# A change to a kernel

A Trainium2 kernel in raw Bass. Each change is traced through the code before it is run; then its result is given, and at the end why.

## The inputs

From the reference program:

~~~python
D_MODEL = 1024
BATCH = 1
SEQ = 512
DEPTH = 2
N_MIXERS = 3
D_FF = 2816
LN_EPS = 1e-5
ALPHA = (2 * DEPTH) ** 0.25
BETA = (8 * DEPTH) ** -0.25
GRID_W = 64
NA_HEADS = 16
NA_HEAD_DIM = D_MODEL // NA_HEADS
NA_ROWS = 8
NA_COLS = 16
NA_QB = 16
HGRN_HEAD_DIM = 128
HGRN_HEADS = D_MODEL // HGRN_HEAD_DIM
HGRN_CHUNK = 64
S5_GROUP_CH = 16
S5_STATE = 64
S5_GROUPS = D_MODEL // S5_GROUP_CH
S5_GROUP_BLOCK = 16
N_NA_LAYERS = (DEPTH + N_MIXERS - 1) // N_MIXERS
N_HGRN_LAYERS = (DEPTH + N_MIXERS - 2) // N_MIXERS
N_S5_LAYERS = (DEPTH + N_MIXERS - 3) // N_MIXERS
kernel_name = 'hybrid_na_hgrn2_s5_macaron_deepnorm_encoder'
_drawn_inputs = setup_inputs
def setup_inputs(seed: int = 0) -> dict:
    key = jax.random.key(seed)
    ks = jax.random.split(key, 24)
    d = D_MODEL
    def nrm(k, shape, s):
        return jax.random.normal(k, shape, jnp.float32) * s
    s5_shape = (N_S5_LAYERS, 2, S5_GROUPS, S5_STATE)
    n_idx = jnp.arange(S5_STATE, dtype=jnp.float32)
    return {
        'x': nrm(ks[0], (BATCH, SEQ, d), 1.0),
        'c': nrm(ks[1], (BATCH, d), 1.0),
        'ada_w': nrm(ks[2], (DEPTH, d, 9 * d), d ** -0.5),
        'ada_b': nrm(ks[3], (DEPTH, 9 * d), 0.01),
        'ln_g': 1.0 + nrm(ks[4], (DEPTH, 3, d), 0.01),
        'ln_b': nrm(ks[5], (DEPTH, 3, d), 0.01),
        'ffn_w_in': nrm(ks[6], (DEPTH, 2, d, 2 * D_FF), d ** -0.5),
        'ffn_w_out': nrm(ks[7], (DEPTH, 2, D_FF, d), BETA * D_FF ** -0.5),
        'na_w_qkv': nrm(ks[8], (N_NA_LAYERS, d, 3 * d), d ** -0.5),
        'na_rpb': nrm(ks[9], (N_NA_LAYERS, NA_HEADS, 2 * NA_ROWS - 1, 2 * NA_COLS - 1), 0.1),
        'na_w_out': nrm(ks[10], (N_NA_LAYERS, d, d), BETA * d ** -0.5),
        'hgrn_w_in': nrm(ks[11], (N_HGRN_LAYERS, d, 5 * d), d ** -0.5),
        'hgrn_lb_logits': nrm(ks[12], (2, DEPTH, d), 0.1),
        'hgrn_norm_g': 1.0 + nrm(ks[13], (N_HGRN_LAYERS, d), 0.01),
        'hgrn_w_out': nrm(ks[14], (N_HGRN_LAYERS, d, d), BETA * d ** -0.5),
        's5_a_re': -0.5 + nrm(ks[15], s5_shape, 0.01),
        's5_a_im': math.pi * n_idx + nrm(ks[16], s5_shape, 0.01),
        's5_log_dt': jax.random.uniform(ks[17], (N_S5_LAYERS, 2, S5_GROUPS), jnp.float32, math.log(1e-3), math.log(1e-1)),
        's5_b_re': nrm(ks[18], (N_S5_LAYERS, S5_GROUPS, S5_STATE, S5_GROUP_CH), (2 * S5_GROUP_CH) ** -0.5),
        's5_b_im': nrm(ks[19], (N_S5_LAYERS, S5_GROUPS, S5_STATE, S5_GROUP_CH), (2 * S5_GROUP_CH) ** -0.5),
        's5_c_re': nrm(ks[20], (N_S5_LAYERS, S5_GROUPS, S5_GROUP_CH, S5_STATE), S5_STATE ** -0.5),
        's5_c_im': nrm(ks[21], (N_S5_LAYERS, S5_GROUPS, S5_GROUP_CH, S5_STATE), S5_STATE ** -0.5),
        's5_d': nrm(ks[22], (N_S5_LAYERS, d), 1.0),
        's5_w_out': nrm(ks[23], (N_S5_LAYERS, d, 2 * d), BETA * d ** -0.5),
    }
def setup_inputs(seed=0):
    import zlib
    import numpy as np
    out = dict(_drawn_inputs(seed))
    spreads = {}
    factors = {'ada_b': 7.337, 'na_rpb': 8.0, 'hgrn_lb_logits': 8.0, 'hgrn_norm_g': 8.0}
    for name, (base, spread) in spreads.items():
        noise = np.random.default_rng([zlib.crc32(name.encode()), seed]).standard_normal(out[name].shape)
        drawn = base * np.exp(spread * noise) if base else spread * noise
        out[name] = jnp.asarray(drawn.astype(out[name].dtype))
    for name, factor in factors.items():
        out[name] = (out[name] * factor).astype(out[name].dtype)
    return out
~~~

## The kernel

This version passes the check below. Parts that the changes do not touch are left out, as marked.

~~~python
from contextlib import ExitStack
import concourse.bass as bass
from concourse import mybir
class Phase:
    def __init__(self, kind, iters, body, kt, ffn=None, layer=None, sub=None, half=None, tile0=0, mixer=None, last=False,
                 per_tile=1, ln=None):
        self.kind, self.iters, self.body, self.kt = kind, iters, body, kt
        self.ffn, self.layer, self.sub, self.half, self.tile0 = ffn, layer, sub, half, tile0
        self.mixer, self.last, self.per_tile, self.ln = mixer, last, per_tile, ln
        self.ada = None
class AdaRide:
    def __init__(self, n, ride0, layer, half0, start=0):
        self.n, self.ride0, self.layer, self.half0, self.start = n, ride0, layer, half0, start
P = 128
# ... lines 15 to 21 left out
T = 512
D = 1024
KT = D // P
F = 2816
FT = F // P
LAYERS = 2
# ... lines 28 to 46 left out
HG_BANK = [0, 1, 2, 0, 1]
MIX_OUT_BANK = [[0, 1, 2, 4], [5, 0, 1, 2]]
CH = 64
NCH = T // CH
# ... lines 51 to 59 left out
HM = D // 2
# ... lines 61 to 70 left out
class Semaphores:
    def __init__(self, sem):
# ... lines 73 to 105 left out
        self.vec_done = sem("vec_done")
        self.silu_c = sem("silu_c")
        self.lb_act = sem("lb_act")
        self.cols = sem("cols")
        self.x_loaded = [sem(f"x_loaded{h}") for h in range(2)]
        self.xt_mm = sem("xt_mm")
        self.xt_done = sem("xt_done")
        self.ada_step = sem("ada_step")
        self.acc_out_ready = sem("acc_out_ready")
        self.ada_reduced = sem("ada_reduced")
        self.rows_copied = sem("rows_copied")
        self.rows_turned = sem("rows_turned")
        self.mods_taken = sem("mods_taken")
        self.fin_in = sem("fin_in")
        self.fin_mm = sem("fin_mm")
        self.shift_done = sem("shift_done")
        self.fin_centred = sem("fin_centred")
        self.fin_scaled = sem("fin_scaled")
        self.fin_ready = [sem(f"fin_ready{h}") for h in range(8)]
        self.out_done = sem("out_done")
        self.tab_zero = sem("tab_zero")
        self.tab_init = sem("tab_init")
        self.tab_in = sem("tab_in")
        self.bias_done = sem("bias_done")
        self.mask_done = sem("mask_done")
        self.q_ready = sem("q_ready")
        self.k_ready = sem("k_ready")
        self.v_ready = sem("v_ready")
        self.vkey_mm = sem("vkey_mm")
        self.vkey_ready = sem("vkey_ready")
        self.s_mm = sem("s_mm")
        self.bias_add = sem("bias_add")
        self.neg_done = sem("neg_done")
        self.exp_done = sem("exp_done")
        self.inv_done = sem("inv_done")
        self.p_ready = sem("p_ready")
        self.pt_mm = sem("pt_mm")
        self.pt_ready0 = sem("pt_ready0")
        self.pt_ready1 = sem("pt_ready1")
        self.pv_mm = sem("pv_mm")
        self.o_copied = sem("o_copied")
        self.o_hi_done = sem("o_hi_done")
        self.o_ready = sem("o_ready")
        self.ev_done = sem("ev_done")
        self.qs_done = sem("qs_done")
        self.gs_done = sem("gs_done")
        self.vtok_mm = sem("vtok_mm")
        self.vtok_ready = sem("vtok_ready")
        self.f_done = sem("f_done")
        self.k1_done = sem("k1_done")
        self.lg_done = sem("lg_done")
        self.cum_done = sem("cum_done")
        self.dd_done = sem("dd_done")
        self.e1_done = sem("e1_done")
        self.e2_done = sem("e2_done")
        self.gs1_done = sem("gs1_done")
        self.gs2_done = sem("gs2_done")
# ... lines 163 to 169 stand in the diff
        self.kkt_mm = sem("kkt_mm")
        self.kkt_ready = sem("kkt_ready")
        self.pp_mm = sem("pp_mm")
        self.st_done = sem("st_done")
        self.inter_mm = sem("inter_mm")
        self.osq_done = sem("osq_done")
        self.ms_mm = sem("ms_mm")
        self.lnv_done = sem("lnv_done")
        self.hrstd_done = sem("hrstd_done")
        self.n1_done = sem("n1_done")
        self.n2_done = sem("n2_done")
        self.hhi_done = sem("hhi_done")
        self.ho_ready = sem("ho_ready")
        self.hconst = sem("hconst")
        self.am_zero = sem("am_zero")
        self.w_loaded = [sem(f"w_loaded{s}") for s in range(5)]
        self.boot_loaded = [sem(f"boot_loaded{s}") for s in range(8)]
        self.ada_loaded = [sem(f"ada_loaded{s}") for s in range(4)]
        self.tab_loaded = [sem(f"tab_loaded{s}") for s in range(2)]
def plan_phases():
    phases = []
    def add(**k):
        phases.append(Phase(**k))
    for ffn in range(4):
        layer, sub = ffn // 2, ffn % 2
        for half, pairs in enumerate(HALF_PAIRS):
            add(kind="in", ffn=ffn, layer=layer, sub=sub, half=half, iters=pairs // 2, body=4, kt=KT, tile0=half * HALF_PAIRS[0])
            add(kind="out", ffn=ffn, layer=layer, sub=sub, half=half, iters=KT // 2, body=4, kt=pairs // 2, tile0=half * HALF_PAIRS[0],
                last=half == 1, per_tile=2, ln=[0, 2, 3, 5][ffn])
        if ffn == 0:
            add(kind="na", iters=NA_HEADS // 2, body=3, kt=KT)
            add(kind="out", ffn=None, mixer="na", iters=KT // 4, body=4, kt=KT, last=True, per_tile=1, ln=1)
        if ffn == 2:
            add(kind="hg", iters=HEADS, body=5, kt=KT)
            add(kind="out", ffn=None, mixer="hg", iters=KT // 4, body=4, kt=KT, last=True, per_tile=1, ln=4)
    half, ride = [4, 0], 0
    for m, (n, layer, start) in enumerate(((0, 0, 1), (1, 0, 0), (2, 0, 0), (6, 1, 1), (7, 1, 0), (8, 1, 0), (11, 1, 0))):
        phases[n].ada = AdaRide(m, ride - start, layer, half[layer] - start, start)
        half[layer] += phases[n].iters - start
        ride += phases[n].iters - start
    assert half == [2 * MODS, 2 * MODS]
    unit = pair = otile = stat = 0
    uses, last_user = [0] * 5, [None] * 5
    for n, ph in enumerate(phases):
        ph.n = n
        ph.u0, ph.p0, ph.y0, ph.t0 = unit, pair, otile, stat
        ph.uses, ph.last_user = list(uses), list(last_user)
        for s in range(ph.body):
            uses[s] += ph.iters
            last_user[s] = unit + (ph.iters - 1) * ph.body + s
        unit += ph.iters * ph.body
        if ph.kind == "in":
            pair += 2 * ph.iters
        if ph.kind == "out":
            otile += KT
            if ph.last:
                stat += KT - 1
    phases[-1].units = unit
    return phases
def build(nc, x_in, c_in, ada_w, ada_b, ln_g, ln_b, ffn_w_in, ffn_w_out, na_w_qkv, na_rpb, na_w_out,
# ... lines 230 to 232 left out
    with ctx:
        def sb(name, shape, dt=F32, where=ctx):
            return where.enter_context(nc.sbuf_tensor(name, shape, dt))
# ... lines 236 to 271 left out
            vrow = sb("vrow", [P, 3, P], where=reg)
        reg = ExitStack()
        with reg:
            g_hi = sb("g_hi", [P, HALF_PAIRS[0], T], F32R, where=reg)
            g_lo = sb("g_lo", [P, HALF_PAIRS[0], T], F32R, where=reg)
            s_tmp = [sb(f"s_tmp{i}", [P, T], where=reg) for i in range(2)]
            g32 = [sb(f"g32_{i}", [P, T], where=reg) for i in range(2)]
            ada_raw = [sb(f"ada_raw{i}", [P, 2, HM], where=reg) for i in range(4)]
            acc = sb("acc", [P, D], where=reg)
            acc_out = sb("acc_out", [P, D], where=reg)
            mod_rows = sb("mod_rows", [P, MAX_RIDES * P], where=reg)
        reg = ExitStack()
        with reg:
            ona_hi = sb("ona_hi", [P, KT, T], F32R, where=reg)
            ona_lo = sb("ona_lo", [P, KT, T], F32R, where=reg)
            q_sb = sb("q_sb", [P, GRID, ROWS], where=reg)
            k_sb = sb("k_sb", [P, ROWS, GRID], where=reg)
            v_win = sb("v_win", [P, CB, ROWS, KW], where=reg)
            v_key = sb("v_key", [P, CB * 2, P], where=reg)
            tab = [sb(f"tab{i}", [P, ROWS, TAB_C], where=reg) for i in range(2)]
            bias = [sb(f"bias{i}", [P, 3, KEYS], where=reg) for i in range(2)]
            p_sb = [sb(f"p_sb{i}", [P, CB, KEYS], where=reg) for i in range(2)]
            p_key = [sb(f"p_key{i}", [P, CB * 2, P], where=reg) for i in range(2)]
            mask = sb("mask", [P, 3, ROWS, KW], where=reg)
            gate = sb("gate", [P, 2], where=reg)
            p_max = [sb(f"p_max{i}", [P, CB], where=reg) for i in range(2)]
            p_neg = [sb(f"p_neg{i}", [P, CB], where=reg) for i in range(2)]
            p_sum = [sb(f"p_sum{i}", [P, CB], where=reg) for i in range(2)]
            p_inv = [sb(f"p_inv{i}", [P, CB], where=reg) for i in range(2)]
        reg = ExitStack()
        with reg:
            ohg_hi = sb("ohg_hi", [P, KT, T], F32R, where=reg)
            ohg_lo = sb("ohg_lo", [P, KT, T], F32R, where=reg)
            raw.append(sb("raw4", [P, KT, P], where=reg))
            w_hi.append(sb("w_hi4", [P, KT, P], F32R, where=reg))
            w_lo.append(sb("w_lo4", [P, KT, P], F32R, where=reg))
            q_raw = sb("q_raw", [P, T], where=reg)
            q_sig = sb("q_sig", [P, T], where=reg)
            v_raw = sb("v_raw", [P, T], where=reg)
            f_sig = [sb(f"f_sig{d}", [P, T], where=reg) for d in range(2)]
            gt_raw = sb("gt_raw", [P, T], where=reg)
            gt_sig = sb("gt_sig", [P, T], where=reg)
            gt = sb("gt", [P, T], where=reg)
            osq = sb("osq", [P, T], where=reg)
            hold = sb("hold", [P, 2], where=reg)
            kk = [zt[0], zt[1]]
            lg = [sb(f"lg{d}", [P, T], where=reg) for d in range(2)]
            cum = [sb(f"cum{d}", [P, T], where=reg) for d in range(2)]
            e1 = [sb(f"e1_{d}", [P, T], where=reg) for d in range(2)]
            am = [sb(f"am{d}", [P, T], where=reg) for d in range(2)]
            st = [sb(f"st{d}", [P, NCH - 1, P], where=reg) for d in range(2)]
            gam = [sb(f"gam{d}", [P, NCH], where=reg) for d in range(2)]
            gam_t = [sb(f"gam_t{d}", [P, NCH], where=reg) for d in range(2)]
            keep = [sb(f"keep{d}", [P, T], BF16, where=reg) for d in range(2)]
            tri = [sb(f"tri{d}", [P, P], U8, where=reg) for d in range(2)]
            tri_f = sb("tri_f", [P, P], where=reg)
            v_tok = h32[0]
# ... lines 329 to 337 stand in the diff
            return g32[h % 2][:]
        def out_half(h):
            return x_tok[:, h // 2, (h % 2) * HM:(h % 2 + 1) * HM]
        table = nc.dram_tensor("bias_rows", [NA_HEADS, RPB_R + 1, TAB_C], F32)
        ps = ctx.enter_context(nc.psum_tensor("ps", [P, 8, 512], F32))
        flat = ps[:].rearrange("p b n -> p (b n)")
        S = Semaphores(lambda name: ctx.enter_context(nc.semaphore(name)))
        block = ctx.enter_context(nc.Block())
        win = ffn_w_in.rearrange("l s (k p) n -> l s p k n", p=P)
        wqkv = na_w_qkv.rearrange("l (k p) n -> l p k n", p=P)
        wna = na_w_out.rearrange("l (k p) n -> l p k n", p=P)
        whg = hgrn_w_in.rearrange("l (k p) (c n) -> l p k c n", p=P, n=D)
        whgo = hgrn_w_out.rearrange("l (k p) n -> l p k n", p=P)
        wout = ffn_w_out.rearrange("l s (k p) n -> l s p k n", p=P)
        ada = ada_w.rearrange("l (k p) n -> l k p n", p=P)
        def unit_of(ph, i, s):
            return ph.u0 + ph.body * i + s
        def source(ph, i, s):
            if ph.kind == "in":
                col = (ph.tile0 + s // 2) * P + (F if s % 2 else 0)
                return win[ph.layer, ph.sub, :, :, bass.ds(i * (2 * P) + col, P)]
            if ph.kind == "na":
                return wqkv[0, :, :, bass.ds(i * P + s * D, P)]
            if ph.kind == "hg":
                return whg[0, :, :, HG_COL[s], bass.ds(i * P if HG_COL[s] else i * 2 * HD, P)]
            if ph.ffn is None:
                w = wna if ph.mixer == "na" else whgo
                return w[0, :, :, bass.ds(i * (4 * P) + s * P, P)]
            k0 = ph.tile0 + (s % 2) * ph.kt
            return wout[ph.layer, ph.sub, :, k0:k0 + ph.kt, bass.ds(i * (2 * P) + (s // 2) * P, P)]
        def slot_free(eng, sem, ph, i, s):
            if isinstance(i, int) and i == 0:
                if ph.last_user[s] is not None:
                    eng.wait_ge(sem, ph.last_user[s] + 1)
            else:
                eng.wait_ge(sem, unit_of(ph, i, s) - ph.body + 1)
        def lot(ph, i, s):
            return i * 16 + 16 * (ph.uses[s] + 1)
        def drive(eng, convert, finish, end, after, ride=None, tail=None, gather=None):
            for n, ph in enumerate(phases):
                def steps(i):
                    for s in range(ph.body):
                        convert(ph, i, s)
                        finish(ph, i - 1, s)
                        if ride is not None and ph.ada is not None:
                            if s == 2:
                                gather(ph, i - 1)
                            ride(ph, i, s)
                    end(ph, i - 1)
                first = 1
                if ph.kind in PIPELINED:
                    steps(1)
                    steps(2)
                    first = 3
                if ph.ada is not None and ph.ada.start == 1:
                    steps(1)
# ... lines 394 to 422 left out
        def _(sp):
# ... lines 424 to 444 left out
            def boot_load(q, row):
                k0, k1 = BOOT_K0[q], BOOT_K0[q + 1]
                src = ada[0, row, :, 0:2 * D].rearrange("p (m c) -> p m c", m=2)[:, :, k0 * P:k1 * P]
                if q == 0:
                    b, dst = row, boot[row][:]
                else:
                    b = (q - 1) * 4 + row // 2
                    dst = boot[b][:, (row % 2) * HM:(row % 2 + 1) * HM]
                    if row == 0 and q == 1:
                        sp.wait_ge(S.ada_step, 4)
                    elif row == 0:
                        sp.wait_ge(S.acc_out_ready, 1)
                sp.dma_start(dst.rearrange("p (m c) -> p m c", m=2), src).then_inc(S.boot_loaded[b], 16)
            def x_load(h):
                c = slice(h * HM, (h + 1) * HM)
# ... lines 460 to 463 left out
            for row in range(4):
                boot_load(0, row)
# ... lines 466 to 470 left out
            for row in range(4, 8):
                boot_load(0, row)
# ... lines 473 to 475 left out
            for row in range(8):
                boot_load(1, row)
            load(phases[0], 0, 2)
            load(phases[0], 0, 3)
            for row in range(8):
                boot_load(2, row)
# ... lines 482 to 507 left out
            for h in range(2):
                for dst, src in ((last_gain(h), ln_g), (last_shift(h), ln_b)):
                    row = src[LAYERS - 1, 2:3, h * HM:(h + 1) * HM]
                    sp.dma_start(dst, row.to_broadcast([P, HM])).then_inc(S.fin_in, 16)
# ... lines 512 to 516 left out
        def _(act):
# ... lines 518 to 559 left out
            def hgrn_step(ph, i, s):
                later = not (isinstance(i, int) and i == 0)
                bank = ps[:, HG_BANK[s], :]
                if s in (0, 1):
# ... lines 564 to 566 left out
                    nc.scalar.activation(f_sig[s][:], bank, ACT.Sigmoid).then_inc(S.ev_done, 1)
# ... lines 568 to 571 left out
                if s == 2:
# ... lines 573 to 576 left out
                    nc.scalar.activation(v_raw[:], bank, ACT.Copy).then_inc(S.ev_done, 1)
                    for d in range(2):
# ... lines 579 to 582 left out
                        nc.scalar.activation(e1[d][:], lg[d][:], ACT.Exp).then_inc(S.e1_done, 1)
                        nc.scalar.activation(lg[d][:], lg[d][:], ACT.Exp, scale=-1.0).then_inc(S.e2_done, 1)
                if s == 3:
# ... lines 586 to 590 left out
                    nc.scalar.activation(q_raw[:], bank, ACT.Copy)
                    nc.scalar.activation(q_sig[:], bank, ACT.Sigmoid).then_inc(S.ev_done, 1)
# ... lines 593 to 596 left out
                if s == 4:
# ... lines 598 to 600 left out
                    nc.scalar.activation(gt_raw[:], bank, ACT.Copy)
                    nc.scalar.activation(gt_sig[:], bank, ACT.Sigmoid).then_inc(S.ev_done, 1)
                    for d in range(2):
                        n = i * 2 + d
                        act.wait_ge(S.gs2_done, n + 1)
                        if later:
                            act.wait_ge(S.st_done, (n - 1) * (NCH - 1))
                        lo = 1 - d
                        nc.scalar.activation(gam[d][:, lo:lo + NCH - 1], gam_t[d][:, lo:lo + NCH - 1], ACT.Exp).then_inc(S.gam_done, 1)
                    if later:
                        root(i - 1, i + 1)
            def log_f(i, d):
                act.wait_ge(S.f_done, i * 2 + d + 1)
                nc.scalar.activation(lg[d][:], f_sig[d][:], ACT.Ln).then_inc(S.lg_done, 1)
# ... lines 615 to 719 left out
        def _(dve):
            count = {"cols": 0}
            def col(ins):
# ... lines 723 to 729 left out
            def finish(ph, i, s):
# ... lines 731 to 740 left out
                if ph.kind == "out" and s % ph.per_tile == ph.per_tile - 1:
# ... lines 742 to 745 left out
                    bank = MIX_OUT_BANK[i][s] if ph.mixer is not None else 4 + j % 2
                    xo = x[:, bass.ds(tile, 1)]
                    if not ph.last:
                        if ph.ln > 0:
                            dve.wait_ge(S.x_ready, KT * ph.ln)
                        nc.vector.scalar_tensor_tensor(out=xo, in0=ps[:, bank, :], scalar=m[:, bass.ds(tile, 1)], in1=xo,
                                                       op0=ALU.mult, op1=ALU.add).then_inc(S.y_read, 1)
                    else:
# ... lines 754 to 757 left out
                        nc.vector.scalar_tensor_tensor(out=xo, in0=ps[:, bank, :], scalar=m[:, bass.ds(tile, 1)],
# ... lines 759 to 808 left out
                dve.wait_ge(S.bias_add, head + 1)
                nc.vector.tensor_scalar(p_neg[hp][:], p_max[hp][:], -1.0, None, ALU.mult).then_inc(S.neg_done, 1)
            def probabilities(j, hp):
                head = j * 2 + hp
                dve.wait_ge(S.exp_done, head + 1)
                nc.vector.reciprocal(p_inv[hp][:], p_sum[hp][:]).then_inc(S.inv_done, 1)
                dve.wait_ge(S.inv_done, head + 1)
                for cb in range(CB):
                    ins = nc.vector.tensor_scalar(p_sb[hp][:, cb], p_sb[hp][:, cb], p_inv[hp][:, cb:cb + 1], None, ALU.mult)
                ins.then_inc(S.p_ready, 1)
            def attended(j):
                dve.wait_ge(S.pv_mm, j * 2 + 2)
                nc.vector.tensor_copy(zt[0][:].rearrange("p (r c) -> p c r", r=ROWS),
                                      ps[:, 7, ::-1].rearrange("p (c r) -> p c r", r=ROWS)).then_inc(S.o_copied, 1)
                dve.wait_ge(S.o_copied, j + 1)
                nc.vector.tensor_scalar(ona_hi[:, bass.ds(j, 1)], zt[0][:], 1.0, None, ALU.mult).then_inc(S.o_hi_done, 1)
                dve.wait_ge(S.o_hi_done, j + 1)
                nc.vector.tensor_tensor(ona_lo[:, bass.ds(j, 1)], zt[0][:], ona_hi[:, bass.ds(j, 1)].bitcast(F32),
                                        ALU.subtract).then_inc(S.o_ready, 1)
            def attend_0(j):
                probabilities(j, 0)
                if not (isinstance(j, int) and j == 0):
                    attended(j - 1)
            def attend_1(j):
                probabilities(j, 1)
                dve.wait_ge(S.pt_mm, j * 2 + 1)
                nc.vector.tensor_copy(p_key[0][:].rearrange("p a b -> p (a b)"),
                                      ps[:, 5:7, :].rearrange("p a b -> p (a b)")).then_inc(S.pt_ready0, 1)
            def end(ph, i):
                if ph.kind == "na" and isinstance(i, int) and i == ph.iters - 1:
                    attend_0(i)
                    attend_1(i)
                    attended(i)
                if ph.kind == "hg" and isinstance(i, int) and i == ph.iters - 1:
                    masked(i, 0)
                    masked(i, 1)
                    states(i, 0)
                    states(i, 1)
                    normed(i)
            def hgrn_step(i, s):
                later = not (isinstance(i, int) and i == 0)
                if s in (0, 1):
                    if later:
                        masked(i - 1, s)
                    forget(i, s)
                if s == 1:
                    if later:
                        states(i - 1, 0)
                    decay(i, 0)
                if s == 2:
                    decay(i, 1)
                    if later:
                        states(i - 1, 1)
                if s == 3:
                    for d in range(2):
                        n = i * 2 + d
# ... lines 865 to 873 stand in the diff
                        dve.wait_ge(S.e1_done, n + 1)
                        nc.vector.tensor_tensor(e1[d][:], q_raw[:], e1[d][:], ALU.mult).then_inc(S.qq_done, 1)
                if s == 4 and later:
                    normed(i - 1)
            def forget(i, d):
                n = i * 2 + d
                dve.wait_ge(S.ev_done, i * 5 + d + 1)
                nc.vector.tensor_scalar(f_sig[d][:], f_sig[d][:], lb1[:, d, bass.ds(i, 1)], lb[:, d, bass.ds(i, 1)],
                                        ALU.mult, ALU.add).then_inc(S.f_done, 1)
                dve.wait_ge(S.f_done, n + 1)
                if not (isinstance(i, int) and i == 0):
                    dve.wait_ge(S.kkt_mm, n - 1)
                nc.vector.tensor_scalar(kk[d][:], f_sig[d][:], -1.0, 1.0, ALU.mult, ALU.add).then_inc(S.k1_done, 1)
            def decay(i, d):
                n = i * 2 + d
                step = 1 - 2 * d
                dve.wait_ge(S.am_zero, 3)
                dve.wait_ge(S.lg_done, n + 1)
                nc.vector.tensor_tensor_scan(out=cum[d][:, ::step], data0=keep[d][:, ::step], data1=lg[d][:, ::step],
                                             initial=0.0, op0=ALU.mult, op1=ALU.add).then_inc(S.cum_done, 1)
                dve.wait_ge(S.cum_done, n + 1)
                b = cum[d][:].rearrange("p (c t) -> p c t", t=CH)
                ref = CH // 2 - d
                last = (CH - 1) * (1 - d)
                nc.vector.tensor_tensor(lg[d][:].rearrange("p (c t) -> p c t", t=CH), b,
                                        b[:, :, ref:ref + 1].to_broadcast([P, NCH, CH]), ALU.subtract).then_inc(S.dd_done, 1)
                lo = 1 - d
                fro = d
                nxt = b[:, lo:lo + NCH - 1, ref:ref + 1].rearrange("p a b -> p (a b)")
                end_ = b[:, fro:fro + NCH - 1, last:last + 1].rearrange("p a b -> p (a b)")
                mine = b[:, fro:fro + NCH - 1, ref:ref + 1].rearrange("p a b -> p (a b)")
                g = gam_t[d][:, lo:lo + NCH - 1]
                if not (isinstance(i, int) and i == 0):
                    dve.wait_ge(S.gam_done, n - 1)
                nc.vector.tensor_tensor(g, end_, mine, ALU.subtract).then_inc(S.gs1_done, 1)
                dve.wait_ge(S.gs1_done, n + 1)
                nc.vector.tensor_tensor(g, g, nxt, ALU.add).then_inc(S.gs2_done, 1)
            def masked(j, d):
                n = j * 2 + d
                dve.wait_ge(S.am_zero, 3)
                dve.wait_ge(S.a_mm, n + 1)
                if not (isinstance(j, int) and j == 0):
                    dve.wait_ge(S.inter_mm, j * 2)
                nc.vector.memset(hold[:, d:d + 1], 0.0)
                nc.vector.copy_predicated(am[d][:].rearrange("p (a b) -> p a b", b=P),
                                          tri[d][:].rearrange("p (a b) -> p a b", a=1).to_broadcast([P, T // P, P]),
                                          ps[:, product_bank(j, d), :].rearrange("p (a b) -> p a b", b=P)).then_inc(S.am_ready, 1)
            def states(j, d):
                n = j * 2 + d
                dve.wait_ge(S.pp_mm, n + 1)
                dve.wait_ge(S.gam_done, n + 1)
                order = list(range(NCH))[::1 - 2 * d]
                for m, ch in enumerate(order[:-1]):
                    new = ps[:, 5 + ch % 2, (ch // 2) * P:(ch // 2 + 1) * P]
                    if m == 0:
                        nc.vector.tensor_copy(st[d][:, m], new).then_inc(S.st_done, 1)
                    else:
                        dve.wait_ge(S.st_done, n * (NCH - 1) + m)
                        nc.vector.scalar_tensor_tensor(out=st[d][:, m], in0=st[d][:, m - 1], scalar=gam[d][:, ch:ch + 1],
# ... lines 933 to 945 left out
            def ada_steps(slot, steps, k, w, row, last, arrived, width=HM):
                dve.wait_ge(*arrived)
                if k == 0:
                    if not (isinstance(slot, int) and slot == 0):
                        dve.wait_ge(S.acc_out_ready, slot)
                    nc.vector.tensor_scalar(acc[:, 0:width], w, c_silu[:, row:row + 1], None, ALU.mult).then_inc(S.ada_step, 1)
                    return
                dve.wait_ge(S.ada_step, steps + k)
                if k < last:
                    nc.vector.scalar_tensor_tensor(out=acc[:, 0:width], in0=w, scalar=c_silu[:, row:row + 1], in1=acc[:, 0:width],
# ... lines 956 to 959 left out
                nc.vector.scalar_tensor_tensor(out=acc_out[:, 0:width], in0=w, scalar=c_silu[:, row:row + 1], in1=acc[:, 0:width],
# ... lines 961 to 966 left out
            def boot_steps(q, rows):
                for k in rows:
                    if q == 0:
                        w, width, arrived = boot[k][:], D, (S.boot_loaded[k], 16)
                    else:
                        b = (q - 1) * 4 + k // 2
                        w, width, arrived = boot[b][:, (k % 2) * HM:(k % 2 + 1) * HM], HM, (S.boot_loaded[b], 48)
                    ada_steps(q, BOOT_BASE[q], k, w, k, BOOT_DVE[q] - 1, arrived, width)
# ... lines 975 to 989 left out
            def boot_columns(q):
                c = slice(BOOT_K0[q], BOOT_K0[q + 1])
                dve.wait_ge(S.ada_reduced, q + 1)
                col(nc.vector.tensor_tensor(mods[:, 0, 0:2, c], ps[:, 7, 0:2 * KT].rearrange("p (m k) -> p m k", k=KT)[:, :, c],
                                            vec[:, 0, 0:2 * KT].rearrange("p (m k) -> p m k", k=KT)[:, :, c], ALU.add))
                col(nc.vector.tensor_scalar(A[:, 0, c], mods[:, 0, 1, c], 1.0, 1.0 / ALPHA, ALU.add, ALU.mult))
                nc.vector.tensor_copy(B[:, 0, c], mods[:, 0, 0, c]).then_inc(S.norm_done, BOOT_K0[q + 1] - BOOT_K0[q])
            def columns(n, layer, sub):
# ... lines 998 to 1002 left out
                col(nc.vector.tensor_scalar(t, sc, 1.0, None, ALU.add))
                col(nc.vector.tensor_tensor(A[:, n], g, t, ALU.mult))
                col(nc.vector.tensor_tensor(t, b, t, ALU.mult))
                col(nc.vector.tensor_tensor(B[:, n], t, sh, ALU.add))
            def scale(n, layer, sub):
                col(nc.vector.tensor_scalar(M[:, n], mods[:, layer, 3 * sub + 2], 1.0 if sub == 1 else 0.5, None, ALU.mult))
# ... lines 1009 to 1097 left out
            for dr in range(2):
# ... lines 1099 to 1101 left out
                col(nc.vector.tensor_tensor(mx, l0, l1, ALU.max))
                col(nc.vector.tensor_tensor(small[:, 0, dr * KT:(dr + 1) * KT], l0, mx, ALU.subtract))
                lb_in = nc.vector.tensor_tensor(small[:, 1, dr * KT:(dr + 1) * KT], l1, mx, ALU.subtract)
                if dr == 0:
                    col(lb_in)
# ... lines 1107 to 1115 left out
            col(nc.vector.tensor_tensor(small[:, 2], small[:, 0], small[:, 1], ALU.add))
            col(nc.vector.reciprocal(small[:, 3], small[:, 2]))
            col(nc.vector.tensor_tensor(lb[:].rearrange("p a b -> p (a b)"), small[:, 1], small[:, 3], ALU.mult))
            col(nc.vector.tensor_scalar(lb1[:], lb[:], -1.0, 1.0, ALU.mult, ALU.add))
# ... lines 1120 to 1135 left out
            col(nc.vector.tensor_scalar(AG[:], vec[:, 0, 72:120].rearrange("p (a b) -> p a b", b=KT), ALPHA, None, ALU.mult))
            col(nc.vector.tensor_scalar(AB[:], vec[:, 1, 72:120].rearrange("p (a b) -> p a b", b=KT), ALPHA, None, ALU.mult))
            col(nc.vector.tensor_copy(AG[:, NLN - 1], vec[:, 0, 112:120]))
            col(nc.vector.tensor_copy(AB[:, NLN - 1], vec[:, 1, 112:120]))
# ... lines 1140 to 1144 left out
        def _(pool):
# ... lines 1146 to 1184 left out
            def make_bias(i):
                for hp in range(2):
# ... lines 1187 to 1190 left out
                    for v in range(3):
                        ins = nc.gpsimd.tensor_tensor(bias[hp][:, v].rearrange("p (a b) -> p a b", b=KW),
# ... lines 1193 to 1205 left out
            def hgrn_constants():
# ... lines 1207 to 1210 left out
                for d in range(2):
                    first = (CH - 1) * d
                    nc.gpsimd.memset(keep[d][:].rearrange("p (c t) -> p c t", t=CH)[:, :, first:first + 1], 0.0).then_inc(S.hconst, 1)
                done = 5
                for d in range(2):
# ... lines 1216 to 1222 left out
                    if d == 0:
                        nc.gpsimd.affine_select(out=tri_f[:, CH:P], in_=tri_f[:, CH:P], compare_op=ALU.is_ge, fill=0.0, base=-CH,
                                                pattern=[[0, CH]], channel_multiplier=1).then_inc(S.hconst, 1)
                    else:
                        nc.gpsimd.affine_select(out=tri_f[:, 0:CH], in_=tri_f[:, 0:CH], compare_op=ALU.is_ge, fill=0.0, base=CH - 1,
                                                pattern=[[0, CH]], channel_multiplier=-1).then_inc(S.hconst, 1)
# ... lines 1229 to 1234 left out
            def gates(i):
# ... lines 1236 to 1242 left out
                for d in range(2):
# ... lines 1244 to 1249 left out
                    part = lambda a: a.rearrange("p (c t) -> p c t", t=CH)[:, lo:lo + NCH - 1]
                    nc.gpsimd.tensor_tensor(part(qg[d][:]), part(e1[d][:]),
                                            gam[d][:, lo:lo + NCH - 1].rearrange("p (a b) -> p a b", b=1).to_broadcast([P, NCH - 1, CH]),
# ... lines 1253 to 1288 left out
        def _(pe):
            def unit(ph, i, s, bank, hi, lo, first, start, stop, ready=None, at0=0, between=None):
                pe.wait_ge(S.w_lo_done, unit_of(ph, i, s) + 1)
                for k in range(ph.kt):
# ... lines 1293 to 1297 left out
                    nc.tensor.matmul(ps[:, bank, :], w_hi[s][:, k, :], a, start=start and k == 0, stop=False)
                    nc.tensor.matmul(ps[:, bank, :], w_hi[s][:, k, :], b, start=False, stop=False)
                    ins = nc.tensor.matmul(ps[:, bank, :], w_lo[s][:, k, :], a, start=False, stop=stop and k == ph.kt - 1)
                ins.then_inc(S.unit_done, 1)
            def first_units(ph, banks, n, free=None):
                for k in range(KT):
                    pe.wait_ge(S.h_hi_done, n * KT + k + 1)
                    for s, bank in enumerate(banks):
# ... lines 1306 to 1310 left out
                        for at in range(0 if k == joins else k, k + 1 if k >= joins else 0):
                            nc.tensor.matmul(ps[:, bank, :], w_hi[s][:, at, :], h_hi[:, at, :], start=at == 0, stop=False)
                            nc.tensor.matmul(ps[:, bank, :], w_lo[s][:, at, :], h_hi[:, at, :], start=False, stop=False)
                for s, bank in enumerate(banks):
                    for k in range(KT):
                        if s == 0:
                            pe.wait_ge(S.h_ready, n * KT + k + 1)
                        ins = nc.tensor.matmul(ps[:, bank, :], w_hi[s][:, k, :], h_lo[:, k, :], start=False, stop=k == KT - 1)
                    ins.then_inc(S.unit_done, 1)
            def out_part(ph, s, ks, bank_free=None):
                hi, lo, ready = (ona_hi, ona_lo, S.o_ready) if ph.mixer == "na" else (ohg_hi, ohg_lo, S.ho_ready)
                bank = MIX_OUT_BANK[0][s]
# ... lines 1323 to 1325 left out
                for k in ks:
                    pe.wait_ge(ready, k + 1)
                    nc.tensor.matmul(ps[:, bank, :], w_hi[s][:, k, :], hi[:, k, :], start=k == 0, stop=False)
                    nc.tensor.matmul(ps[:, bank, :], w_hi[s][:, k, :], lo[:, k, :], start=False, stop=False)
                    ins = nc.tensor.matmul(ps[:, bank, :], w_lo[s][:, k, :], hi[:, k, :], start=False, stop=k == KT - 1)
                if ks[-1] == KT - 1:
                    ins.then_inc(S.unit_done, 1)
            def token_sums(bank, src, first):
                for b in range(T // P):
                    ins = nc.tensor.matmul(ps[:, bank, b:b + 1], src[:, b * P:(b + 1) * P], mean_w[:, 0:1], start=first and b == 0,
                                           stop=not first and b == T // P - 1, skip_group_check=True)
                return ins
            def spread(bank, row):
                for b in range(T // P):
                    ins = nc.tensor.matmul(ps[:, bank, b * P:(b + 1) * P], tok[:, row, b:b + 1].to_broadcast([P, P]), ident[:],
# ... lines 1341 to 1460 left out
            def scores(i):
                pe.wait_ge(S.q_ready, i + 1)
                pe.wait_ge(S.k_ready, i + 1)
                if isinstance(i, int) and i == 0:
                    pe.wait_ge(S.v_ready, 1)
                else:
                    pe.wait_ge(S.bias_add, i * 2)
                if not (isinstance(i, int) and i < 2):
                    pe.wait_ge(S.o_copied, i - 1)
                q = q_sb[:].rearrange("p a b -> p (a b)")
                for cb in range(CB):
                    k0 = KEY_START[cb]
                    for hp in range(2):
                        r = slice(64 * hp, 64 * hp + 64)
                        ins = nc.tensor.matmul(ps[:, SCORE_BANK[hp][cb // 2], (cb % 2) * KEYS:(cb % 2 + 1) * KEYS],
                                               q[r, (CB - 1 - cb) * P:(CB - cb) * P], k_sb[r, :, k0:k0 + KW], start=True, stop=True)
                ins.then_inc(S.s_mm, 2)
            def turn(i, hp):
                pe.wait_ge(S.p_ready, i * 2 + hp + 1)
                if hp == 0:
                    pe.wait_ge(S.vkey_ready, i + 1)
                else:
                    pe.wait_ge(S.pt_ready0, i + 1)
                for w in range(CB * 2):
                    ins = nc.tensor.transpose(ps[:, 5 + w // 4, (w % 4) * P:(w % 4 + 1) * P],
                                              p_sb[hp][:, w // 2, (w % 2) * P:(w % 2 + 1) * P], ident[:])
                ins.then_inc(S.pt_mm, 1)
            def values(i):
                if not (isinstance(i, int) and i == 0):
                    pe.wait_ge(S.o_copied, i)
                pe.wait_ge(S.pt_ready0, i + 1)
                pe.wait_ge(S.pt_ready1, i + 1)
                if not (isinstance(i, int) and i == NA_HEADS // 2 - 1):
                    pe.wait_ge(S.bias_add, i * 2 + 4)
                for w in range(CB * 2):
                    cb = w // 2
                    for hp in range(2):
                        r = slice(64 * hp, 64 * hp + 64)
                        ins = nc.tensor.matmul(ps[r, 7, (CB - 1 - cb) * P:(CB - cb) * P], v_key[:, w, r], p_key[hp][:, w, :],
                                               start=w % 2 == 0, stop=w % 2 == 1)
                ins.then_inc(S.pv_mm, 2)
            def values_by_token(i):
                pe.wait_ge(S.ev_done, i * 5 + 3)
                if not (isinstance(i, int) and i == 0):
                    pe.wait_ge(S.kkt_ready, i * 2)
                for b in range(T // P):
                    ins = nc.tensor.transpose(ps[:, 3, b * P:(b + 1) * P], v_raw[:, b * P:(b + 1) * P], ident[:])
                ins.then_inc(S.vtok_mm, 1)
            def hgrn(j, part):
                first = isinstance(j, int) and j == 0
                if part in (0, 1):
                    d = part
                    n = j * 2 + d
                    pe.wait_ge(S.kk_done, n + 1)
                    pe.wait_ge(S.qq_done, n + 1)
                    bank = product_bank(j, d)
                    if bank == 0:
                        pe.wait_ge(S.ev_done, j * 5 + 6)
                    elif d == 1:
# ... lines 1520 to 1531 stand in the diff
                    elif first:
                        pe.wait_ge(S.vtok_ready, 1)
                    else:
                        pe.wait_ge(S.lnv_done, j)
                    for b in range(T // P):
                        c = slice(b * P, (b + 1) * P)
                        ins = nc.tensor.transpose(ps[:, 3, c], kk[d][:, c], ident[:])
                    ins.then_inc(S.kkt_mm, 1)
                if part in (1, 2):
                    d = part - 1
                    n = j * 2 + d
                    pe.wait_ge(S.vtok_ready, j + 1)
                    pe.wait_ge(S.kkt_ready, n + 1)
                    if d == 1 or not first:
                        pe.wait_ge(S.st_done, n * (NCH - 1))
                    for ch in range(NCH):
                        r = slice(CH * (ch % 2), CH * (ch % 2 + 1))
                        c = slice((ch // 2) * P, (ch // 2 + 1) * P)
                        ins = nc.tensor.matmul(ps[:, 5 + ch % 2, (ch // 2) * P:(ch // 2 + 1) * P], kk_tok[d][r, c], v_tok[r, c],
                                               start=True, stop=True)
                    ins.then_inc(S.pp_mm, 1)
                if part == 3:
                    if not first:
                        pe.wait_ge(S.n1_done, j)
                    for d in range(2):
                        n = j * 2 + d
                        pe.wait_ge(S.am_ready, n + 1)
                        for b in range(T // P):
                            c = slice(b * P, (b + 1) * P)
                            nc.tensor.matmul(ps[:, 7, c], v_tok[:, c], am[d][:, c], start=d == 0 and b == 0, stop=False,
                                             skip_group_check=True)
                    for d in range(2):
                        n = j * 2 + d
                        pe.wait_ge(S.qg_done, n + 1)
                        order = list(range(NCH))[::1 - 2 * d]
                        for m, ch in enumerate(order[1:]):
                            pe.wait_ge(S.st_done, n * (NCH - 1) + m + 1)
                            ins = nc.tensor.matmul(ps[:, 7, ch * CH:(ch + 1) * CH], st[d][:, m], qg[d][:, ch * CH:(ch + 1) * CH],
                                                   start=False, stop=d == 1 and m == NCH - 2, skip_group_check=True)
                        ins.then_inc(S.inter_mm, 1)
                if part == 4:
                    pe.wait_ge(S.osq_done, j + 1)
                    nc.tensor.matmul(ps[:, 3, :], head_w[:], osq[:], start=True, stop=True).then_inc(S.ms_mm, 1)
            pe.wait_ge(S.const_done, 3)
            pe.wait_ge(S.c_in, 16 * 3)
            nc.tensor.transpose(ps[:, 6, 2 * P:2 * P + 48], vrow[0:48, 2, :], ident[0:48, 0:48]).then_inc(S.vec_mm, 1)
            pe.wait_ge(S.silu_c, 1)
            pe.wait_ge(S.small_in, 16 * 4)
            for t in range(2):
                ins = nc.tensor.transpose(ps[:, 6, t * P:t * P + 120], vrow[0:120, t, :], ident[0:120, 0:120])
            ins.then_inc(S.vec_mm, 1)
            x_turned(0)
            boot_idle(12)
            reduce_boot(0)
            pe.wait_ge(S.vec_done, 2)
            pe.wait_ge(S.w_hi_done, 1)
# ... lines 1588 to 1609 left out
            for ph in phases:
# ... lines 1611 to 1613 left out
                if ph.kind == "in":
                    def units(i):
                        if ph.half == 0 and isinstance(i, int) and ph.n == 0:
                            pe.wait_ge(S.pair_free, 2)
                        elif ph.half == 0 and isinstance(i, int):
# ... lines 1619 to 1626 left out
                        if ph.half == 0 and isinstance(i, int):
# ... lines 1628 to 1646 left out
                if ph.kind in ("in", "out"):
                    peeled = ph.kind == "in" and ph.half == 0 or ph.ada is not None and ph.ada.start == 1
# ... lines 1649 to 1752 left out
~~~

## The check

Each version is built for the chip and then run in the instruction-level simulator with its race detector on. The run must end, and the outputs must be finite and agree with the reference within bounds. A version can fail by a data race, a semaphore race, a deadlock, NaN or inf, wrong values, a read of memory that it has not written, or a refusal by the build. The simulator fills memory that was never written with NaN and refuses most reads of bytes that still belong to an earlier tile.

## Change 1, to the kernel above

~~~diff
--- before.py
+++ after.py
@@ -163,7 +163,6 @@
         self.gam_done = sem("gam_done")
         self.qq_done = sem("qq_done")
         self.kk_done = sem("kk_done")
-        self.early_done = sem("early_done")
         self.qg_done = sem("qg_done")
         self.a_mm = sem("a_mm")
         self.am_ready = sem("am_ready")
@@ -329,9 +328,6 @@
             on = h32[1]
             kk_tok = [zsum, qsum]
             qg = [sq, mean]
-            kk_early = [lg[0], lg[1]]
-            def half_of(tile, d):
-                return tile[:].rearrange("p (c t) -> p c t", t=CH)[:, :, d * (CH // 2):(d + 1) * (CH // 2)]
         def last_gain(h):
             return s_tmp[h % 2][:]
         def last_shift(h):
@@ -865,9 +861,6 @@
                         dve.wait_ge(S.k1_done, n + 1)
                         dve.wait_ge(S.e2_done, n + 1)
                         nc.vector.tensor_tensor(kk[d][:], kk[d][:], lg[d][:], ALU.mult).then_inc(S.kk_done, 1)
-                        dve.wait_ge(S.kk_done, n + 1)
-                        nc.vector.tensor_copy(half_of(kk_early[d], d), half_of(kk[d], d))
-                        nc.vector.memset(half_of(kk_early[d], 1 - d), 0.0).then_inc(S.early_done, 1)
                     dve.wait_ge(S.qs_done, i + 1)
                     for d in range(2):
                         n = i * 2 + d
@@ -1520,12 +1513,9 @@
                         pe.wait_ge(S.am_ready, n)
                     elif not first:
                         pe.wait_ge(S.am_ready, n - 1)
-                    pe.wait_ge(S.early_done, n + 1)
-                    for part_of, keys_of in ((1 - d, kk[d]), (d, kk_early[d])):
-                        for b in range(T // P):
-                            two = slice(b * P // CH, (b + 1) * P // CH)
-                            a = ps[:, bank, :].rearrange("p (c t) -> p c t", t=CH)[:, two, part_of * (CH // 2):(part_of + 1) * (CH // 2)]
-                            ins = nc.tensor.matmul(a, keys_of[:, b * P:(b + 1) * P], half_of(e1[d], part_of)[:, two, :], start=True, stop=True)
+                    for b in range(T // P):
+                        c = slice(b * P, (b + 1) * P)
+                        ins = nc.tensor.matmul(ps[:, bank, c], kk[d][:, c], e1[d][:, c], start=True, stop=True)
                     ins.then_inc(S.a_mm, 1)
                     if d == 1:
                         pe.wait_ge(S.kkt_ready, n)
~~~

### Trace

1. The diff, hunk by hunk.
 - Semaphores: `early_done` is deleted.
 - Buffers: the name `kk_early = [lg[0], lg[1]]` and the helper `half_of` are deleted. No storage goes, since `kk_early` was an alias of `lg`.
 - DVE `hgrn_step`, s == 3: the self-wait `dve.wait_ge(S.kk_done, n + 1)`, a half copy of `kk[d]` into `lg[d]`, and a memset of the other half with its increment are deleted.
 - PE `hgrn`, part 0/1: the `early_done` wait and eight half-width matmuls per direction become four, `ps[:, bank, c]` from `kk[d][:, c]` and `e1[d][:, c]`. `a_mm` still rises by 1.

2. Names and counts. The only printed wait on `early_done` is on PE, and it is deleted together with the only printed increment. `kk_done` keeps one increment per direction: head 0 gives 1 and 2, head 3 gives 7 and 8, head 7 gives 15 and 16. PE waits `kk_done >= n + 1` for n = 0..15, which matches. `a_mm` still reaches 16, and `masked` waits `a_mm >= n + 1`. No wait is left without its increment.

3. Legality of the new matmul. Both operands are [128, 128] fp32 SBUF slices with c = 0:128, 128:256, 256:384, 384:512. The output is 128 columns of one bank, and the four trips cover its 512 columns. Each has `start=True, stop=True`; the Trainium skill's PSUM page says the first-matmul flag clears written bits over the bank without touching data. No later trip accumulates onto an earlier one, so the data of all four survive.

4. Are the operands written before PE reads them? `kk[d]` is finished by `nc.vector.tensor_tensor(kk[d][:], kk[d][:], lg[d][:], ALU.mult).then_inc(S.kk_done, 1)`, and PE waits for it. `e1[d]` is finished by the product that raises `qq_done`, and PE waits for that too. The deleted `early_done` wait was there for the copy and memset that are gone. This closes.

5. Does removing the DVE self-wait leave a hazard? After the d = 0 product comes the d = 1 product, on other tiles. Then follow `q_raw` and `e1` products, which read neither `kk` nor `lg`. No new read-after-write is exposed.

6. Does ACT overwrite `lg[d]` too early? `log_f(i, d)` writes it after `f_done >= i * 2 + d + 1`. For head 1, d = 0, that increment comes from `forget(1, 0)`, which the DVE queue places behind `masked(0, 0)`. That call waits `a_mm >= 1`, and PE gives this only after `kk_done >= 1`, so the read of `lg[0]` is complete. For d = 1, `masked(0, 1)` and `a_mm >= 2` do the same. The same chain holds for a middle head. The last head has no successor.

7. Does a bank get overwritten early? The waits on `ev_done` and `am_ready` ahead of the matmuls are kept. The bank is read by `masked` after `a_mm`. The definition of `product_bank` is not printed, but neither it nor the calls to it change. No new sharing appears.

8. What values did the removed half split control? `decay` makes `lg = cum - cum[ref]` per 64-step chunk, ref = 32 for d = 0 and 31 for d = 1. ACT then makes `e1 = exp(lg)` and `lg = exp(-lg)`. So `e1` is q times exp(cum_t - cum_ref), and `kk` is k times exp(cum_ref - cum_s). As f is below 1, `cum` falls with time for d = 0. Queries with t < 32 have a large factor, and keys with s > 32 have a large factor.

9. Old products for d = 0. Second-half queries (`part_of` = 1) used the full `kk`: query factor at most 1, key factor over at most 31 steps. First-half queries used `kk_early`, where `half_of(kk_early[d], 1 - d)` is zero: the second-half keys were removed. No product contained both large factors. Direction 1 is the mirror image.

10. New products. For t = 0 and s = 63 the factor is exp(cum_0 - cum_63), the inverse of 63 steps of decay. fp32 overflows at about exp(88.7), so a mean log f below about -1.41 over 63 steps is enough, with k and q of order one. Each factor alone spans half of that, near exp(45), so `e1` and `kk` stay finite.

11. Do the inputs reach that? `lb` is the softmax share of the second logit. `hgrn_lb_logits` has std 0.1 * 8 = 0.8, so the difference of two logits has std 1.13. Silu of c through `ada_w` gives shift and scale std near 0.6, so a gate pre-activation has a token part of std about 1.15 and a per-channel offset of about 0.65 to 0.7.
 - Take lb = 0.09 (about 2 sigma) and offset -1.6 (about 2.35 sigma). Three-point averaging gives log f = -1.41, -2.17 and -0.44 with weights 2/3, 1/6, 1/6: mean -1.375, or -87 over 63 steps.
 - A chunk sum has std near 6, and there are 8 chunks, so the worst chunk of that channel passes -90.
 - The line of such pairs lies about 3 sigma out. Over 2 * 1024 direction-channels that leaves a few channels. Overflow in at least one product is likely, though not certain by hand.

12. What follows an overflow? The PE sum over 128 channels gives inf, or NaN where opposite infinities meet, in PSUM at entries with key after query. Are these kept? `copy_predicated(am..., tri..., ps...)` copies only selected entries and `tri` is causal, so dropped entries leave the zeros of `am`. The selected entries contain exp(cum_t - cum_s) at most 1 and are the same as before. A predicated copy does not multiply inf by zero, so the final output by itself could stay finite.

13. That narrows step 10: the fault is a non-finite value on the way, written by the matmul into `ps[:, bank, c]` and then taken as a data operand by `copy_predicated`. Whether the simulator objects to a non-finite operand that the predicate drops is not shown in the code. The Trainium skill does not say. The predicate already hides every finite masked entry, so the only numerical effect of the removed split was to keep those entries in range.

14. Weighing. Ordering, semaphores, bank use and operand shapes all close (steps 2 to 7). Kept values are unchanged. The remaining risk is overflow of the masked first-half-query by second-half-key products, likely with lower bounds spread by the factor 8. The forecast is that inf or NaN appears in the intra-chunk product in PSUM before masking; the alternative is a pass, if the drawn decays stay short of exp(88) or the dropped entries are tolerated.

Verdict before the run: it produces NaN or inf (chance of passing: 30 in 100).

### Result

The version produced NaN or inf.

~~~text
NonfiniteError: ps has 302 nonfinite elements, 0.4608154296875%
~~~

## Trying a fix

Steps 9, 10 and 12 found it: the 302 nonfinite elements of ps, 0.4608% of 128 x 512, fit one product bank. The full kk by e1 matmul needs headroom; exact powers of two on q, k and v supply it and cancel in the output.

~~~diff
--- before.py
+++ after.py
@@ -571,5 +571,5 @@
                     if later:
                         act.wait_ge(S.vtok_mm, i)
-                    nc.scalar.activation(v_raw[:], bank, ACT.Copy).then_inc(S.ev_done, 1)
+                    nc.scalar.activation(v_raw[:], bank, ACT.Copy, scale=2.0 ** 60).then_inc(S.ev_done, 1)
                     for d in range(2):
                         n = i * 2 + d
@@ -585,5 +585,5 @@
                         act.wait_ge(S.qs_done, i)
                         act.wait_ge(S.n1_done, i - 1)
-                    nc.scalar.activation(q_raw[:], bank, ACT.Copy)
+                    nc.scalar.activation(q_raw[:], bank, ACT.Copy, scale=2.0 ** -30)
                     nc.scalar.activation(q_sig[:], bank, ACT.Sigmoid).then_inc(S.ev_done, 1)
                     if later:
@@ -877,5 +877,5 @@
                 if not (isinstance(i, int) and i == 0):
                     dve.wait_ge(S.kkt_mm, n - 1)
-                nc.vector.tensor_scalar(kk[d][:], f_sig[d][:], -1.0, 1.0, ALU.mult, ALU.add).then_inc(S.k1_done, 1)
+                nc.vector.tensor_scalar(kk[d][:], f_sig[d][:], -(2.0 ** -30), 2.0 ** -30, ALU.mult, ALU.add).then_inc(S.k1_done, 1)
             def decay(i, d):
                 n = i * 2 + d
~~~

Each masked product shrinks by 2^60, about exp(41.6), so a chunk decay near exp(128) fits. Both am times v_tok and st times qg return to the old scale. No wait or count changes. Risks: states grow by 2^30, small factors approach underflow near the same decay, a left-out line likely uses q_raw only in a product with q_sig, and a drawn decay may be larger still. These weigh less than the headroom gained. Chance of passing: 80 in 100.

The patched version passed the check.

The run confirms that 60 powers of two keep every product finite for these inputs, and that q, k and v scales cancel within the bounds; the patched version was not run on a chip. The patch cures the fault here by headroom, not by a bound: stronger decay would overflow again. It keeps the whole change and gives up range near underflow. That `q_raw` enters left-out lines only as a factor was a guess. No hunk was tested alone.

## Why change 1 failed

The rule is fp32 range, from the code's arithmetic: a matmul computes every pair in its block, so on each channel the key operand times the query operand, with the sizes of k and q and any scale included, and their sum over the channels have to stay below about exp(88.7), even where a predicate later drops the entry. Cross-chunk pairs in the 128-wide block meet the same way as pairs inside one chunk.

Before the change, for d = 0, `kk_early` zeroed the late keys for early queries; d = 1 is the mirror image. The refusal of a non-finite element comes from the message. Chip harm is unclear: the predicate should drop these entries, but the lines filling `tri` are partly left out.

The trace in hindsight. Steps 8 to 10 decided it, and step 13 placed it before the output. Step 11 has a slip: "-0.44" should be -0.46 (f = 0.09 + 0.91 × 0.597 = 0.633), which moves the mean from -1.375 to about -1.38; 63 steps still give -87. A second slip there is the chunk-sum std "near 6": its three points have a std of about 0.5 per step, so about 4 over 63 independent steps; the worst of 8 chunks then still lies near -92, past -90. Step 10 names only pairs inside a chunk and leaves out the cross-chunk ones. For the same reason step 12's "at entries with key after query" is too narrow: for d = 0 an early query of the block's second chunk also meets a late key of its first chunk, a key that comes before it.

The first result settles that some products overflow, and that the simulator objects to non-finite elements in `ps`, the doubt of step 13. The patched version's pass bears out that range was the fault, since no wait or matmul moved. Step 12 rested on left-out lines for the causal `tri` and the zeros of `am`, step 7 on an unprinted `product_bank`, and step 11's spreads were estimates.

To carry over. When a split of a product with mid-chunk exponential factors is merged, bound the query operand times the key operand on each channel, scales included, and their sum, over every computed pair, including pairs that a later mask drops and pairs from two chunks in one block.
